# A change to a kernel

A Trainium2 kernel in Tile. Each change is traced through the code before it is run; then its result is given, and at the end why.

## The inputs

From the reference program:

~~~python
D_MODEL = 1024
BATCH = 1
SEQ = 512
DEPTH = 2
POOL_WINDOWS = (2, 4, 8, 16)
POOL_GROUPS = len(POOL_WINDOWS)
POOL_GROUP_DIM = D_MODEL // 8
POOL_DIM = POOL_GROUPS * POOL_GROUP_DIM
POOL_WMAX = max(POOL_WINDOWS)
HEAD_DIM = 64
N_Q_HEADS = D_MODEL // 128
N_KV_HEADS = 2
GQA_GROUP = N_Q_HEADS // N_KV_HEADS
ATTN_DIM = N_Q_HEADS * HEAD_DIM
KV_DIM = N_KV_HEADS * HEAD_DIM
WINDOW = 128
BLOCK = 128
ROPE_THETA = 500000.0
ROT_DIM = HEAD_DIM // 4
N_BRANCHES = 2
IN_DIM = POOL_DIM + ATTN_DIM + 2 * KV_DIM + N_BRANCHES * D_MODEL
D_FF = 2816
EPS = 1e-6
kernel_name = "hybrid_pool_swa_macaron"
_drawn_inputs = setup_inputs
def setup_inputs(seed: int = 0) -> dict:
    key = jax.random.key(seed)
    ks = jax.random.split(key, 17)
    f32 = jnp.float32
    def w(k, shape, fan_in):
        return jax.random.normal(k, shape, f32) * (fan_in ** -0.5)
    def gain(k, shape):
        return 1.0 + 0.05 * jax.random.normal(k, shape, f32)
    L = DEPTH
    return {
        "x": jax.random.normal(ks[0], (BATCH, SEQ, D_MODEL), f32),
        "ln_ffn1": gain(ks[1], (L, D_MODEL)),
        "w_ffn1_gu": w(ks[2], (L, D_MODEL, 2 * D_FF), D_MODEL),
        "w_ffn1_down": w(ks[3], (L, D_FF, D_MODEL), D_FF),
        "ln_mix": gain(ks[4], (L, D_MODEL)),
        "w_in": w(ks[5], (L, D_MODEL, IN_DIM), D_MODEL),
        "pool_w": w(ks[6], (L, POOL_GROUPS, POOL_GROUP_DIM, POOL_GROUP_DIM), POOL_GROUP_DIM),
        "pool_scale": 1.0 + 0.1 * jax.random.normal(ks[7], (L, POOL_DIM), f32),
        "w_pool_branch": w(ks[8], (L, POOL_DIM, D_MODEL), POOL_DIM),
        "q_norm": gain(ks[9], (L, HEAD_DIM)),
        "k_norm": gain(ks[10], (L, HEAD_DIM)),
        "sinks": 0.5 * jax.random.normal(ks[11], (L, N_Q_HEADS), f32),
        "w_attn_branch": w(ks[12], (L, ATTN_DIM, D_MODEL), ATTN_DIM),
        "w_out": w(ks[13], (L, D_MODEL, D_MODEL), D_MODEL),
        "ln_ffn2": gain(ks[14], (L, D_MODEL)),
        "w_ffn2_gu": w(ks[15], (L, D_MODEL, 2 * D_FF), D_MODEL),
        "w_ffn2_down": w(ks[16], (L, D_FF, D_MODEL), D_FF),
    }
def setup_inputs(seed=0):
    import zlib
    import numpy as np
    out = dict(_drawn_inputs(seed))
    spreads = {}
    factors = {'q_norm': 8.0, 'k_norm': 8.0, 'sinks': 49.945}
    for name, (base, spread) in spreads.items():
        noise = np.random.default_rng([zlib.crc32(name.encode()), seed]).standard_normal(out[name].shape)
        drawn = base * np.exp(spread * noise) if base else spread * noise
        out[name] = __import__('jax').numpy.asarray(drawn.astype(out[name].dtype))
    for name, factor in factors.items():
        out[name] = (out[name] * factor).astype(out[name].dtype)
    return out
~~~

## The kernel

This version passes the check below.

~~~python
import math
import numpy as np
import concourse.bass as bass
import concourse.tile as tile
from concourse import mybir
from concourse._compat import with_exitstack
F32 = mybir.dt.float32
F32R = mybir.dt.float32r
BF16 = mybir.dt.bfloat16
I32 = mybir.dt.int32
AF = mybir.ActivationFunctionType
ALU = mybir.AluOpType
AX = mybir.AxisListType
PSUM = bass.MemoryType.PSUM
P = 128
L = 2
S = 512
D = 1024
KT = D // P
FF = 2816
HT = S // 2
ORDER = ("a11", "s2", "s1", "s3", "a12", "s4", "a22")
FIRST = ("a11", "a12", "s2", "s1", "s3", "s4", "a22")
B11, T1, T2, T3, T4, B21, B22 = range(7)
HALVES = (0, 4, 1, 5, 2, 6, 3, 7)
NB = S // P
HQ = 8
HKV = 2
G = 4
HD = 64
ROT = 16
EPS = 1e-6
WIN = (2, 4, 8, 16)
CH = 1024
NEG = -1e30
TB = 6
RING = 16
RAW = 7
HI, LO = 4, 3
WARM = 20
KEYS = (-3,)
NORMS = (-2, -1, 1)
HEADS = ((0, 2, 2), (0, 3, 3), (6, 9, 9), (12, 15, 15))
ATT = tuple(tuple(4 + 3 * n + d for d in (0, 1, 2, 5, 6, 9, 10)) for n in range(8))
POOL = ((-3, -2, 0, 0), (-2, -1, 8, 8), (12, 14, 17, 17), (18, 20, 25, 25))
C_ID = 0
C_LQ = C_ID + P
C_LT = C_LQ + P
C_UT = C_LT + P
C_COS = C_UT + P
C_SIN = C_COS + NB * ROT
C_WC = C_SIN + NB * ROT
C_N = C_WC + 4 * 16
def _consts():
    c = np.zeros((P, C_N), np.float32)
    i = np.arange(P)
    c[:, C_ID:C_ID + P] = np.eye(P)
    c[:, C_LQ:C_LQ + P] = i[None, :] <= i[:, None]
    c[:, C_LT:C_LT + P] = i[:, None] <= i[None, :]
    c[:, C_UT:C_UT + P] = i[:, None] > i[None, :]
    inv = np.float32(500000.0) ** (-np.arange(0, ROT, 2, dtype=np.float32) / np.float32(ROT))
    ang = np.arange(S, dtype=np.float32)[:, None] * inv[None, :].astype(np.float32)
    cos, sin = np.cos(ang).astype(np.float32), np.sin(ang).astype(np.float32)
    cc = np.concatenate([cos, cos], 1).reshape(NB, P, ROT).transpose(1, 0, 2)
    ss = np.concatenate([-sin, sin], 1).reshape(NB, P, ROT).transpose(1, 0, 2)
    c[:, C_COS:C_COS + NB * ROT] = cc.reshape(P, -1)
    c[:, C_SIN:C_SIN + NB * ROT] = ss.reshape(P, -1)
    for g, w in enumerate(WIN):
        t = np.arange(16)
        c[:, C_WC + g * 16:C_WC + (g + 1) * 16] = (w / np.minimum(t + 1, w))[None, :]
    return c
def groups(start):
    g = [(0, (384, 384)), (768, (512, 512)), (1792, (512, 512))]
    return g if start else [g[1], g[0], g[2]]
class InOrder:
    def __init__(self, tc, engine):
        self.tc, self.engine = tc, engine
    def __getattr__(self, name):
        call = getattr(self.engine, name)
        return lambda *args, **kw: self.tc.keep_in_program_order(call(*args, **kw))
class Engines:
    def __init__(self, tc):
        nc = tc.nc
        self.tensor, self.vector, self.scalar, self.gpsimd, self.sync = (
            InOrder(tc, e) for e in (nc.tensor, nc.vector, nc.scalar, nc.gpsimd, nc.sync)
        )
@with_exitstack
def trunk(ctx, tc, xT, consts, vecs, rows, w_g4, w_g3, w_d8, w_d6, w_qkv, w_u, w_pool, w_gate, w_br, w_out, out):
    nc = Engines(tc)
    pool = lambda name, bufs, **kw: ctx.enter_context(tc.tile_pool(name=name, bufs=bufs, **kw))
    wh_, wl_, xl = pool("wh", HI, side="left"), pool("wl", LO, side="left"), pool("xl", 1, side="left")
    cp, rw, xp = pool("cp", 1, side="right"), pool("rw", RAW, side="right"), pool("xp", 1, side="right")
    tp, sp = pool("tp", TB, side="right"), pool("sp", 2, side="right")
    pa = pool("pa", 1, space=PSUM)
    cst = cp.tile([P, C_N], F32, name="cst")
    vec = cp.tile([P, L, 3 * KT + 4], F32, name="vec")
    row = cp.tile([P, L, 2 * HD + HQ], F32, name="row")
    ones = cp.tile([P, P], F32, name="ones")
    x = xp.tile([P, KT, S], F32, name="x")
    nc.scalar.dma_start(out=vec, in_=vecs)
    nc.gpsimd.dma_start(out=row, in_=rows.rearrange("l n -> (l n)").partition_broadcast(P))
    nc.gpsimd.memset(ones, 1.0)
    onesr = cp.tile([P, P], F32R, name="onesr")
    warm = cp.tile([P, 2 * P], BF16, name="warm_in")
    nc.vector.memset(warm, 0.0)
    nc.vector.tensor_copy(out=onesr, in_=ones)
    pw = pa.tile([P, S], F32, name="pt_pv")
    for _ in range(WARM):
        nc.tensor.matmul(pw[:, :2 * P], warm[:, :P], warm, start=True, stop=True)
    nc.scalar.activation(out=sp.tile([P, 1], F32, name="warm"), in_=ones[:, 0:1], func=AF.Silu)
    ident = cst[:, C_ID:C_ID + P]
    def bc(ap, n, where=1):
        return ap.unsqueeze(where).broadcast_to([*ap.shape[:where], n, *ap.shape[where:]])
    def temp(name, dt=F32):
        return tp.tile([P, S], dt, name=name, tag="t")
    def halves(t):
        return t.rearrange("p (i t) -> p i t", t=HT)
    def split(hi, lo, src, scale=None, between=lambda: None):
        if scale is None:
            nc.scalar.copy(out=hi, in_=src)
            between()
            nc.vector.tensor_tensor(out=lo, in0=src, in1=hi.bitcast(F32), op=ALU.subtract)
        else:
            nc.scalar.activation(out=hi, in_=src, func=AF.Copy, scale=scale)
            between()
            nc.vector.scalar_tensor_tensor(
                out=lo, in0=src, scalar=scale, in1=hi.bitcast(F32), op0=ALU.mult, op1=ALU.subtract
            )
    class Weights:
        def __init__(self):
            self.plan, self.loads, self.hi, self.lo = [], [], [], []
            self.at = self.loaded = self.summed = 0
            self.sums = None
            for l in range(L):
                for f in range(2):
                    if f == 1:
                        for kind, src, n in (("u", w_u[l], 2), ("qkv", w_qkv[l], 6), ("u", w_u[l, 2:], 2),
                                             ("gate", w_gate[l], 2 * KT), ("br", w_br[l], KT)):
                            for i in range(n):
                                self.add(kind, CH, src[i])
                        for m in HALVES:
                            self.add("out", CH, w_out[l, m])
                    plain = l == f == 0
                    for gi, (at, group) in enumerate(groups(plain)):
                        for i, n in enumerate(group):
                            w = w_g4[l, f, (at - 768) // 512 + i] if at else w_g3[l, f, i]
                            if plain and gi == i == 0:
                                for j in range(2):
                                    for c in range(4):
                                        self.add("plain", 2 * n, w[j, c])
                            else:
                                self.block(w, 2 * n, FIRST if 2 * gi + i == int(plain) else ORDER)
                        for m in (HALVES if f == 1 and gi == 2 else range(KT)):
                            w = w_d8[l, f, at // 1024, m] if at else w_d6[l, f, m]
                            self.add("dn", sum(group), w)
        def add(self, kind, n, src=None, more=None, of=None):
            c = dict(kind=kind, n=n, src=src, more=more, of=of, uses=2, raw=None)
            self.plan.append(c)
            if src is not None:
                self.loads.append(c)
            return c
        def block(self, w, n, order):
            at, name, first = len(self.plan), {}, len(self.loads)
            src = {"a11": (w[0], None), "s1": (w[1], w[1, 2:]), "s3": (w[0], w[1]), "a12": (w[0, 2:], None),
                   "a22": (w[1, 2:], None), "s2": (None, None), "s4": (None, None)}
            for k in order:
                for c in range(2):
                    s, m = src[k]
                    name[k, c] = self.add(k, n, None if s is None else s[c], None if m is None else m[c])
            for c in range(2):
                name["s2", c]["of"] = name["a11", c], name["s1", c]
                name["s4", c]["of"] = name["s2", c], name["a12", c]
                for k in ("a11", "s1", "a12"):
                    name[k, c]["uses"] += 1
            head = [name[k, c] for k in (("a11", "s1") if order is FIRST else ("s1",)) for c in range(2)]
            rest = [c for c in self.loads[first:] if not any(c is h for h in head)]
            self.loads[first:] = head + rest
        def fetch(self, c, issue=True):
            c["raw"] = rw.tile([P, CH], F32, name="raw")
            self.loaded += 1
            if issue:
                self.issue(c)
        def issue(self, c):
            nc.sync.dma_start(out=c["raw"][:, :c["n"]], in_=c["src"])
            if c["more"] is not None:
                nc.gpsimd.dma_start(out=c["raw"][:, :c["n"]], in_=c["more"], accum_op=ALU.add)
        def load(self):
            while self.loaded < len(self.loads) and (
                self.loaded < RAW or self.loads[self.loaded - RAW]["uses"] == 0
            ):
                self.fetch(self.loads[self.loaded])
        def add_up(self, upto):
            while self.summed < min(upto, len(self.plan)):
                c = self.plan[self.summed]
                if c["of"] is not None:
                    if self.sums is None:
                        return
                    a, b = c["of"]
                    if a["of"] is None:
                        c["raw"] = self.sums.tile([P, CH], F32, name="sums")
                        a["uses"] -= 1
                    else:
                        c["raw"] = a["raw"]
                    n = c["n"]
                    nc.vector.tensor_tensor(
                        out=c["raw"][:, :n], in0=a["raw"][:, :n], in1=b["raw"][:, :n], op=ALU.add
                    )
                    b["uses"] -= 1
                self.summed += 1
        def high(self, upto):
            while len(self.hi) < min(upto, self.summed):
                c = self.plan[len(self.hi)]
                self.hi.append(wh_.tile([P, CH], F32R, name="wh"))
                nc.scalar.copy(out=self.hi[-1][:, :c["n"]], in_=c["raw"][:, :c["n"]])
                c["uses"] -= 1
        def low(self, upto):
            while len(self.lo) < min(upto, len(self.hi)):
                i = len(self.lo)
                c, n = self.plan[i], self.plan[i]["n"]
                self.lo.append(wl_.tile([P, CH], F32R, name="wl"))
                nc.vector.tensor_tensor(
                    out=self.lo[-1][:, :n], in0=c["raw"][:, :n], in1=self.hi[i].bitcast(F32)[:, :n], op=ALU.subtract
                )
                c["uses"] -= 1
        def parts_of_first(self, k):
            c = self.plan[0]
            if k == 0:
                self.hi.append(wh_.tile([P, CH], F32R, name="wh"))
                self.lo.append(wl_.tile([P, CH], F32R, name="wl"))
            cols = slice(k * c["n"] // 2, (k + 1) * c["n"] // 2)
            split(self.hi[0][:, cols], self.lo[0][:, cols], c["raw"][:, cols])
            c["uses"] -= k * 2
        def prep(self):
            self.used += 1
            self.low(self.used + LO)
            self.add_up(self.used + HI + 1)
            self.high(self.used + HI)
            self.low(self.used + LO)
            self.load()
        used = 0
        def take(self, kind):
            c = self.at
            self.at += 1
            assert self.plan[c]["kind"] == kind and c < len(self.lo), (kind, self.plan[c]["kind"])
            return self.hi[c], self.lo[c]
    W = Weights()
    def term(pt, i, n, wh, wl, ah, al):
        nc.tensor.matmul(pt, wh, ah, start=i == 0, stop=False)
        nc.tensor.matmul(pt, wh, al, start=False, stop=False)
        nc.tensor.matmul(pt, wl, ah, start=False, stop=i == n - 1)
    def gemm(pt, terms, hooks={}):
        for i, t in enumerate(terms):
            if i in hooks:
                hooks[i]()
            term(pt, i, len(terms), *t)
    def pairs(w, acts, base=0):
        cols = [slice((base + k) * P, (base + k + 1) * P) for k in range(len(acts))]
        return [(w[0][:, c], w[1][:, c], *a) for c, a in zip(cols, acts)]
    bank = {}
    def mm():
        return bank["mm"].tile([P, S], F32, name="mm")
    def rsqrt(y, v):
        t = sp.tile(list(v.shape), F32, name="rs_t%d" % math.prod(v.shape[1:]))
        nc.vector.tensor_scalar(
            out=y.bitcast(I32), in0=v.bitcast(I32), scalar1=1, scalar2=None, op0=ALU.logical_shift_right
        )
        nc.vector.tensor_scalar(
            out=y.bitcast(I32), in0=y.bitcast(I32), scalar1=-1.0, scalar2=float(0x5F3759DF),
            op0=ALU.mult, op1=ALU.add,
        )
        for _ in range(3):
            nc.vector.tensor_tensor(out=t, in0=y, in1=y, op=ALU.mult)
            nc.vector.scalar_tensor_tensor(out=t, in0=t, scalar=-0.5, in1=v, op0=ALU.mult, op1=ALU.mult)
            nc.vector.scalar_tensor_tensor(out=y, in0=t, scalar=1.5, in1=y, op0=ALU.add, op1=ALU.mult)
    class Norm:
        def __init__(self, gain, halves):
            self.gain, self.halves = gain, halves
            self.acc = None
            self.h = self.rstd = None
        def split(self, k, between=lambda: None):
            g = self.gain[:, k:k + 1]
            if self.h is None:
                self.h = xl.tile([P, 7 * 4 * HT], F32R, name="xgh")
                self.l = xl.tile([P, 7 * 4 * HT], F32R, name="xgl")
                self.spare = [t[:, KT * S:] for t in (self.h, self.l)]
                if self.halves:
                    self.h, self.l = (t.rearrange("p (i k t) -> p i k t", i=7, k=4) for t in (self.h, self.l))
                else:
                    self.h, self.l = (t[:, :KT * S].rearrange("p (k t) -> p k t", k=KT) for t in (self.h, self.l))
            if not self.halves:
                split(self.h[:, k, :], self.l[:, k, :], x[:, k, :], scale=g, between=between)
            elif k < 4:
                split(*self.of(B11, k), halves(x[:, k, :])[:, 0:1, :], scale=g, between=between)
                self.first(k)
            else:
                xg = self.scaled(k)
                bh, bl = self.of(B21, k - 4, 2)
                nc.scalar.copy(out=bh, in_=halves(xg))
                between()
                self.others(k - 4, xg, lambda: nc.vector.tensor_tensor(
                    out=bl, in0=halves(xg), in1=bh.bitcast(F32), op=ALU.subtract
                ))
        def of(self, i, j, n=1):
            return [t[:, i:i + n, j, :] for t in (self.h, self.l)]
        def scaled(self, k):
            xg = temp("xg")
            nc.scalar.activation(out=xg, in_=x[:, k, :], func=AF.Copy, scale=self.gain[:, k:k + 1])
            return xg
        def first(self, j):
            d = temp("d")[:, :HT]
            nc.vector.tensor_tensor(out=d, in0=x[:, j, :HT], in1=x[:, j, HT:], op=ALU.subtract)
            split(*self.of(T1, j), halves(d), scale=self.gain[:, j:j + 1])
        def others(self, j, xg, between=lambda: None):
            t, u = temp("t23"), temp("t4")[:, :HT]
            gj = self.gain[:, j:j + 1]
            nc.vector.scalar_tensor_tensor(
                out=t[:, HT:], in0=x[:, j, HT:], scalar=gj, in1=xg[:, HT:], op0=ALU.mult, op1=ALU.subtract
            )
            nc.vector.scalar_tensor_tensor(
                out=t[:, :HT], in0=x[:, j, :HT], scalar=gj, in1=t[:, HT:], op0=ALU.mult, op1=ALU.subtract
            )
            nc.vector.tensor_tensor(out=u, in0=xg[:, :HT], in1=t[:, :HT], op=ALU.subtract)
            between()
            split(*self.of(T2, j, 2), halves(t))
            split(*self.of(T4, j), halves(u))
        def split_plain(self, k, b12):
            g = self.gain[:, k:k + 1]
            if self.h is None:
                self.h, self.l = (
                    xl.tile([P, 7 * 4 * HT], F32R, name=n).rearrange("p (i k t) -> p i k t", i=7, k=4)
                    for n in ("xgh", "xgl")
                )
            if k < 4:
                split(*self.of(B11, k), halves(x[:, k, :])[:, 0:1, :], scale=g)
                split(*(t[:, k:k + 1, :] for t in b12), halves(x[:, k, :])[:, 1:2, :], scale=g)
            else:
                split(*self.of(B21, k - 4, 2), halves(x[:, k, :]), scale=g)
        def square(self, k):
            if self.acc is None:
                self.acc = xp.tile([P, S], F32, name="ssq")
                nc.scalar.activation(out=self.acc, in_=x[:, k, :], func=AF.Square)
            else:
                sq = temp("sq")
                nc.scalar.activation(out=sq, in_=x[:, k, :], func=AF.Square)
                nc.vector.tensor_tensor(out=self.acc, in0=self.acc, in1=sq, op=ALU.add)
        def sums(self):
            pt = pa.tile([P, S], F32, name="pt_tp")
            for b in range(NB):
                nc.tensor.matmul(
                    pt[:, b:b + 1], self.acc[:, b * P:(b + 1) * P], ones[:, 0:1], start=True, stop=True
                )
            v = sp.tile([P, NB], F32, name="rs_v")
            nc.vector.tensor_scalar(
                out=v, in0=pt[:, :NB], scalar1=1.0 / D, scalar2=EPS, op0=ALU.mult, op1=ALU.add
            )
            self.rstd = xp.tile([P, NB], F32, name="rstd")
            rsqrt(self.rstd, v)
            if self.halves:
                return
            hi, lo = sp.tile([P, NB], F32R, name="rs_h"), sp.tile([P, NB], F32, name="rs_l")
            nc.vector.tensor_copy(out=hi, in_=self.rstd)
            nc.vector.tensor_tensor(out=lo, in0=self.rstd, in1=hi.bitcast(F32), op=ALU.subtract)
            self.diag = [tp.tile([P, NB, P], F32R, name="diag", tag="t") for _ in range(2)]
            for d, r in zip(self.diag, (hi.bitcast(F32), lo)):
                nc.vector.tensor_tensor(out=d, in0=bc(ident, NB), in1=bc(r, P, 2), op=ALU.mult)
        def spread(self):
            pr = pa.tile([P, S], F32, name="pt_pv")
            for i, d in enumerate(self.diag):
                nc.tensor.matmul(pr, onesr, d.rearrange("p b t -> p (b t)"), start=i == 0, stop=i == 1)
            self.R = xp.tile([P, S], F32, name="R")
            nc.scalar.copy(out=self.R, in_=pr)
        def terms(self, w):
            return pairs(w, [(self.h[:, k, :], self.l[:, k, :]) for k in range(KT)])
    @with_exitstack
    def ffn(ctx, nm, nxt, last):
        hp = ctx.enter_context(tc.tile_pool(name="hp", bufs=1, reuse_waits="tile"))
        ep = ctx.enter_context(tc.tile_pool(name="ep", bufs=1, reuse_waits="tile"))
        sums = ctx.enter_context(tc.tile_pool(name="sums", bufs=2, reuse_waits="tile"))
        bank["mm"] = ctx.enter_context(tc.tile_pool(name="pf", bufs=6, space=PSUM, reuse_waits="tile"))
        def open_sums():
            W.sums = sums
            W.low(W.used + LO)
            W.add_up(W.used + HI + 1)
            W.high(W.used + HI)
            W.low(W.used + LO)
            W.load()
        turns = []
        def block(n, base, hid, order):
            pt = {}
            def product(i, b, kind, go):
                first = b not in pt
                if first:
                    pt[b] = [mm()[:, :n] for _ in range(2)]
                for c in range(2):
                    wh, wl = (t[:, :2 * n].rearrange("p (k f) -> p k f", k=2) for t in W.take(kind))
                    for q in range(2):
                        for k in range(2):
                            ah, al = (t[:, i, 2 * c + k, q * P:(q + 1) * P] for t in (nm.h, nm.l))
                            for j, (s, m) in enumerate(((ah, wh), (ah, wl), (al, wh))):
                                nc.tensor.matmul(
                                    pt[b][q], s, m[:, k, :], start=first and c == k == j == 0,
                                    stop=c == k == 1 and j == 2, skip_group_check=True,
                                )
                    if c == 0:
                        W.prep()
                if kind in order[:2]:
                    turn()
                after = go() if go else None
                W.prep()
                if after:
                    after()
            def each(make):
                return [make(q) for q in range(2)]
            new = lambda name: [ep.tile([P, 512], F32, name=f"{name}{q}")[:, :n] for q in range(2)]
            r1, sa, u2, v = {}, {}, {}, {}
            rs = lambda b: nm.rstd[:, b:b + 1]
            def p1():
                r1.update(enumerate(new("r")))
                each(lambda q: nc.scalar.copy(out=r1[q], in_=pt[1][q]))
                if W.sums is None:
                    open_sums()
            def p2():
                if nm.rstd is not None:
                    gate()
            def gate():
                sa.update(enumerate(new("sa")))
                each(lambda q: nc.scalar.activation(out=sa[q], in_=pt[1][q], func=AF.Silu, scale=rs(q)))
            def q6():
                u2.update(enumerate(new("u")))
                each(lambda q: nc.vector.tensor_tensor(out=u2[q], in0=r1[q], in1=pt[2][q], op=ALU.subtract))
                if nm.rstd is None:
                    nm.sums()
                    gate()
            def p5():
                v.update(enumerate(new("v")))
                each(lambda q: nc.vector.tensor_tensor(out=v[q], in0=r1[q], in1=pt[3][q], op=ALU.add))
            def q7():
                each(lambda q: nc.vector.tensor_tensor(out=v[q], in0=pt[2][q], in1=v[q], op=ALU.subtract))
            def p3():
                each(lambda q: nc.vector.tensor_tensor(out=u2[q], in0=u2[q], in1=pt[3][q], op=ALU.add))
                def rest():
                    each(lambda q: nc.scalar.activation(out=u2[q], in_=u2[q], func=AF.Silu, scale=rs(q + 2)))
                    each(lambda q: nc.vector.scalar_tensor_tensor(
                        out=v[q], in0=v[q], scalar=rs(q + 2), in1=u2[q], op0=ALU.mult, op1=ALU.mult
                    ))
                return rest
            def a22():
                each(lambda q: nc.vector.tensor_tensor(out=r1[q], in0=pt[2][q], in1=r1[q], op=ALU.subtract))
                each(lambda q: nc.vector.scalar_tensor_tensor(
                    out=r1[q], in0=r1[q], scalar=rs(q), in1=sa[q], op0=ALU.mult, op1=ALU.mult
                ))
            steps = {"a11": (B11, 1, p1), "s2": (T2, 2, q6), "s1": (T1, 3, p5), "s3": (T3, 2, q7),
                     "a12": (B21, 1, p2), "s4": (B22, 3, p3), "a22": (T4, 2, a22)}
            for kind in order:
                i, b, go = steps[kind]
                product(i, b, kind, go)
            turns.extend((r1[q], q, base, n, hid, q) for q in range(2))
            for q in range(2):
                turned(v[q], q + 2, base, n, hid, q)
        def turned(src, b, base, n, hid, q):
            pt = pa.tile([P, S], F32, name=("pt_tp", "pt_pv")[q])
            for j in range(n // P):
                nc.tensor.transpose(pt[:, j * P:(j + 1) * P], src[:, j * P:(j + 1) * P], ident)
            split(
                *(t[:, base:base + n // P, b * P:(b + 1) * P] for t in hid),
                pt[:, :n].rearrange("p (j t) -> p j t", t=P),
            )
        def turn():
            for t in turns[:2]:
                turned(*t)
            turns[:2] = []
        def plain(n, base, hid):
            b12 = [sums.tile([P, 4 * HT], F32R, name="sums").rearrange("p (k t) -> p k t", k=4) for _ in range(2)]
            pts = [mm()[:, :n] for _ in range(6)]
            for k in range(KT):
                nm.split_plain(k, b12)
                if k < 2:
                    W.parts_of_first(k)
                elif k % 2 == 0:
                    W.high(k // 2 + 1)
                    W.low(k // 2 + 1)
            for k in range(KT):
                nm.square(k)
            combos = [lambda j=j: nm.first(j) for j in range(4)]
            combos += [lambda j=j: nm.others(j, nm.scaled(j + 4)) for j in range(4)]
            act = []
            for j in range(2):
                if j:
                    pts = pts[4:] + [pa.tile([P, S], F32, name=name)[:, :n] for name in ("pt_tp", "pt_pv")]
                for c in range(4):
                    wh, wl = (t[:, :2 * n].rearrange("p (k f) -> p k f", k=2) for t in W.take("plain"))
                    for k in range(2):
                        kt = 2 * c + k
                        for b in range(NB):
                            half = b // 2
                            a = nm.of(B21, kt - 4, 2) if kt >= 4 else (nm.of(B11, kt), [t[:, kt:kt + 1, :] for t in b12])[half]
                            cols = slice(b % 2 * P, (b % 2 + 1) * P)
                            ah, al = (t[:, half if kt >= 4 else 0, cols] for t in a)
                            term(pts[b], kt, KT, ah, al, wh[:, k, :], wl[:, k, :])
                    if j == 0 and c == 2:
                        nm.sums()
                    W.prep()
                    for _ in range(2 if j == c // 2 == 0 else 1):
                        if combos:
                            combos.pop(0)()
                    if j == 0 and c == 3:
                        for b in range(NB):
                            act.append(ep.tile([P, 512], F32, name=("sa0", "sa1", "u0", "u1")[b])[:, :n])
                            nc.scalar.activation(
                                out=act[b], in_=pts[b], func=AF.Silu, scale=nm.rstd[:, b:b + 1]
                            )
            for b in range(NB):
                u = ep.tile([P, 512], F32, name=("r0", "r1", "v0", "v1")[b])[:, :n]
                nc.vector.scalar_tensor_tensor(
                    out=u, in0=pts[b], scalar=nm.rstd[:, b:b + 1], in1=act[b], op0=ALU.mult, op1=ALU.mult
                )
                turns.append((u, b, base, n, hid, b % 2))
        def down(hid, kts, final, ms):
            half = kts // 2
            def part(pd, w, ks):
                for k in ks:
                    cols = slice(k * P, (k + 1) * P)
                    term(pd, k, kts, w[0][:, cols], w[1][:, cols], hid[0][:, k, :], hid[1][:, k, :])
            def done(m, pd):
                nc.vector.scalar_tensor_tensor(
                    out=x[:, m, :], in0=pd, scalar=0.5, in1=x[:, m, :], op0=ALU.mult, op1=ALU.add
                )
                if final and nxt is not None:
                    nxt.split(m, W.prep)
                    nxt.square(m)
                    return
                if final and last:
                    nc.sync.dma_start(out=out[m * P:(m + 1) * P, :], in_=x[:, m, :])
                W.prep()
            begun = []
            for i in range(3):
                begun.append((mm(), W.take("dn")))
                part(*begun[-1], range(half))
                if i == 1:
                    turn()
            for m, b in zip(ms, begun):
                part(*b, range(half, kts))
                done(m, b[0])
            for m in ms[3:]:
                pd = mm()
                part(pd, W.take("dn"), range(kts))
                done(m, pd)
        for gi, (_, group) in enumerate(groups(nm is first)):
            hid = [hp.tile([P, 8, S], F32R, name=n) for n in ("hh", "hl")]
            base = 0
            for i, n in enumerate(group):
                if nm is first and gi == i == 0:
                    plain(n, base, hid)
                else:
                    block(n, base, hid, FIRST if W.sums is None else ORDER)
                base += n // P
            final = gi == 2
            if final:
                W.sums = None
            down(hid, base, final, HALVES if final and nxt is not None and nxt.halves or final and last else list(range(KT)))
    @with_exitstack
    def mix(ctx, l, nm, nxt):
        ap = ctx.enter_context(tc.tile_pool(name="ap", bufs=1, reuse_waits="tile"))
        ah, al = (ap.tile([P, 4, S], F32R, name=n) for n in ("ah", "al"))
        rp = ctx.enter_context(tc.tile_pool(name="rp", bufs=RING, reuse_waits="tile"))
        mp = ctx.enter_context(tc.tile_pool(name="mp", bufs=1, reuse_waits="tile"))
        bank["mm"] = ctx.enter_context(tc.tile_pool(name="ps", bufs=4, space=PSUM, reuse_waits="tile"))
        psc = ctx.enter_context(tc.tile_pool(name="psc", bufs=1, space=PSUM, reuse_waits="tile"))
        gains = row[:, l, 0:HD], row[:, l, HD:2 * HD]
        sinks = row[:, l, 2 * HD:]
        qs = [rp.tile([P, HQ, HD], F32, name="q", tag="r") for _ in range(NB)]
        wph, wpl = (t[:, 4 * S:5 * S] for t in nm.spare)
        us = [rp.tile([P, S], F32, name="u", tag="r") for _ in WIN]
        rs = mp.tile([P, NB, HQ], F32, name="hrs")
        ssq = mp.tile([P, NB, HQ], F32, name="hss")
        qp = ctx.enter_context(tc.tile_pool(name="qp", bufs=2, reuse_waits="tile"))
        qT = {}
        kT = mp.tile([P, S], F32, name="kT")
        ph, pl = (t[:, :4 * S].rearrange("p (k t) -> p k t", k=4) for t in nm.spare)
        kv = mp.tile([P, NB, 4, HD], F32, name="kv")
        nsink = sp.tile([P, HQ], F32, name="nsink")
        nc.vector.tensor_scalar(out=nsink, in0=sinks, scalar1=-1.0, scalar2=None, op0=ALU.mult)
        def pooled(i, pt):
            nc.vector.tensor_tensor(out=us[i], in0=pt, in1=nm.R, op=ALU.mult)
        def window(g):
            w, cur, step = WIN[g], us[g], 1
            while step < w:
                nx = temp("win")
                nc.vector.tensor_copy(out=nx[:, :step], in_=cur[:, :step])
                nc.vector.tensor_tensor(out=nx[:, step:], in0=cur[:, step:], in1=cur[:, :S - step], op=ALU.add)
                cur, step = nx, step * 2
            yield
            nc.vector.tensor_tensor(
                out=cur[:, 0:16], in0=cur[:, 0:16], in1=cst[:, C_WC + g * 16:C_WC + (g + 1) * 16], op=ALU.mult
            )
            d = temp("d")
            nc.vector.scalar_tensor_tensor(
                out=d, in0=cur, scalar=1.0 / w, in1=us[g], op0=ALU.mult, op1=ALU.subtract
            )
            dh, dl = temp("dh", F32R), temp("dl", F32R)
            split(dh, dl, d)
            yield
            pt = mm()
            gemm(pt, [(wph[:, g * P:(g + 1) * P], wpl[:, g * P:(g + 1) * P], dh, dl)])
            yield
            split(ph[:, g, :], pl[:, g, :], pt, scale=vec[:, l, 3 * KT + g:3 * KT + g + 1])
            yield
        def rotate(z, n, cos, sin):
            shape = [*z.shape[:-1], ROT]
            ra = sp.tile(shape, F32, name="ra", tag="ra")
            rb = sp.tile(shape, F32, name="rb", tag="rb")
            nc.vector.tensor_tensor(out=ra, in0=z[..., 0:ROT], in1=cos, op=ALU.mult)
            nc.vector.tensor_tensor(out=rb[..., 0:8], in0=z[..., 8:16], in1=sin[..., 0:8], op=ALU.mult)
            nc.vector.tensor_tensor(out=rb[..., 8:16], in0=z[..., 0:8], in1=sin[..., 8:16], op=ALU.mult)
            nc.vector.tensor_tensor(out=z[..., 0:ROT], in0=ra, in1=rb, op=ALU.add)
        def sums(z, out):
            sq = temp("hsq")[:, :math.prod(out.shape[1:]) * HD].rearrange("p (h d) -> p h d", d=HD)
            nc.scalar.activation(
                out=sq.rearrange("p (b h) d -> p b h d", b=z.shape[1]) if len(z.shape) == 4 else sq, in_=z,
                func=AF.Square,
            )
            nc.vector.tensor_reduce(
                out=out, in_=sq.rearrange("p (b h) d -> p b h d", b=z.shape[1]) if len(z.shape) == 4 else sq,
                axis=AX.X, op=ALU.add,
            )
        def rms(r, s):
            nc.vector.tensor_scalar(out=s, in0=s, scalar1=1.0 / HD, scalar2=EPS, op0=ALU.mult, op1=ALU.add)
            rsqrt(r, s)
        def keys():
            z, s = kv[:, :, 0:HKV, :], sp.tile([P, NB, HKV], F32, name="hsk")
            r = sp.tile([P, NB, HKV], F32, name="hrk")
            sums(z, s)
            rms(r, s)
            nc.vector.tensor_tensor(out=z, in0=z, in1=bc(r, HD, 3), op=ALU.mult)
            nc.vector.tensor_tensor(out=z, in0=z, in1=bc(bc(gains[1], HKV), NB), op=ALU.mult)
            rotate(z, HKV, *(
                bc(cst[:, c:c + NB * ROT].rearrange("p (b d) -> p b d", b=NB), HKV, 2) for c in (C_COS, C_SIN)
            ))
            yield
        def norms():
            for h in range(0, HQ, 4):
                for b in range(NB):
                    sums(qs[b][:, h:h + 4, :], ssq[:, b, h:h + 4])
                yield
            rms(rs, ssq)
            nc.vector.tensor_scalar(out=rs, in0=rs, scalar1=HD ** -0.5, scalar2=None, op0=ALU.mult)
            yield
        def heads(b):
            z = qs[b]
            nc.vector.tensor_tensor(out=z, in0=z, in1=bc(gains[0], HQ), op=ALU.mult)
            rotate(z, HQ, *(bc(cst[:, c + b * ROT:c + (b + 1) * ROT], HQ) for c in (C_COS, C_SIN)))
            yield
            sl = slice(b * P, (b + 1) * P)
            pt = pa.tile([P, S], F32, name="pt_tp")
            for j in range(G):
                nc.tensor.transpose(
                    pt[:, j * P:(j + 1) * P], z[:, 2 * j:2 * j + 2, :].rearrange("p h d -> p (h d)"), ident
                )
            pk = pa.tile([P, S], F32, name="pt_pv")
            nc.tensor.transpose(pk[:, :P], kv[:, b, 0:2, :].rearrange("p h d -> p (h d)"), ident)
            yield
            nc.scalar.copy(out=kT[:, sl], in_=pk[:, :P])
            qT[b] = qp.tile([P, G, P], F32, name="qT")
            nc.scalar.copy(out=qT[b], in_=pt.rearrange("p (j t) -> p j t", j=G))
            yield
        def attend(b, jp):
            js = slice(2 * jp, 2 * jp + 2)
            lo = max(b * P - P, 0)
            sl = slice(b * P, (b + 1) * P)
            group = [slice(h * HD, (h + 1) * HD) for h in range(HKV)]
            sc = psc.tile([P, G, 2 * P], F32, name="sc")
            for j in range(2):
                for h, pr in enumerate(group):
                    nc.tensor.matmul(
                        sc[:, 2 * h + j, (0 if b else P):], qT[b][pr, 2 * jp + j, :], kT[pr, lo:(b + 1) * P],
                        start=True, stop=True,
                    )
            s = sp.tile([P, G, P], F32, name="s")
            if b:
                nc.scalar.copy(out=s, in_=sc[:, :, 0:P])
            else:
                nc.gpsimd.memset(s, NEG)
            yield
            nc.vector.copy_predicated(
                out=s, mask=bc(cst[:, C_LQ:C_LQ + P].bitcast(I32), G), data=sc[:, :, P:]
            )
            four = lambda t: t.rearrange("p (h j) -> p h j", h=HKV)
            m = sp.tile([P, G], F32, name="m")
            nc.vector.tensor_reduce(out=m, in_=s, axis=AX.X, op=ALU.max)
            scale = sp.tile([P, G], F32, name="scale")
            nc.vector.tensor_copy(
                out=four(scale), in_=rs[:, b, 0:HQ].rearrange("p (j h) -> p h j", h=HKV)[:, :, js]
            )
            nm_ = sp.tile([P, G], F32, name="nm")
            nc.vector.scalar_tensor_tensor(out=nm_, in0=m, scalar=-1.0, in1=scale, op0=ALU.mult, op1=ALU.mult)
            nc.vector.tensor_tensor(out=four(nm_), in0=four(nm_), in1=four(nsink)[:, :, js], op=ALU.min)
            es = sp.tile([P, G], F32, name="es")
            nc.vector.tensor_tensor(out=four(es), in0=four(nm_), in1=four(sinks)[:, :, js], op=ALU.add)
            den = sp.tile([P, G], F32, name="den")
            for j in range(G):
                nc.scalar.activation(
                    out=s[:, j, :], in_=s[:, j, :], func=AF.Exp, bias=nm_[:, j:j + 1], scale=scale[:, j:j + 1],
                    accum_out=den[:, j:j + 1],
                )
            nc.scalar.activation(out=es, in_=es, func=AF.Exp)
            yield
            nc.vector.tensor_tensor(out=den, in0=den, in1=es, op=ALU.add)
            nc.vector.reciprocal(out=den, in_=den)
            for j in range(G):
                nc.scalar.activation(out=s[:, j, :], in_=s[:, j, :], func=AF.Copy, scale=den[:, j:j + 1])
            yield
            pt = pa.tile([P, S], F32, name="pt_tp")
            for j in range(G):
                nc.tensor.transpose(pt[:, j * P:(j + 1) * P], s[:, j, :], ident)
            pt = pt.rearrange("p (j t) -> p j t", j=G)
            yield
            p1 = temp("p1").rearrange("p (j t) -> p j t", j=G)
            nc.vector.tensor_tensor(out=p1, in0=pt, in1=bc(cst[:, C_LT:C_LT + P], G), op=ALU.mult)
            if b:
                p0 = temp("p0").rearrange("p (j t) -> p j t", j=G)
                nc.vector.tensor_tensor(out=p0, in0=pt, in1=bc(cst[:, C_UT:C_UT + P], G), op=ALU.mult)
            yield
            pv = pa.tile([P, S], F32, name="pt_pv")
            pairs_of = lambda t, h: t[:, 2 * h:2 * h + 2, :].rearrange("p j t -> p (j t)")
            if b:
                for h, pr in enumerate(group):
                    nc.tensor.matmul(pv[pr, :2 * P], kv[:, b - 1, 2 + h, :], pairs_of(p0, h), start=True, stop=False)
            for h, pr in enumerate(group):
                nc.tensor.matmul(pv[pr, :2 * P], kv[:, b, 2 + h, :], pairs_of(p1, h), start=b == 0, stop=True)
            yield
            split(ah[:, js, sl], al[:, js, sl], pv[:, :2 * P].rearrange("p (j t) -> p j t", j=2))
            yield
        work = [keys(), norms(), *(heads(b) for b in range(NB)), *(attend(n // HKV, n % HKV) for n in range(NB * HKV)),
                *(window(g) for g in range(len(WIN)))]
        beside = {}
        for g, at in zip(work, [KEYS, NORMS, *HEADS, *ATT, *POOL]):
            for t in at:
                beside.setdefault(t, []).append(g)
        def side(t):
            for g in beside.pop(t, ()):
                next(g)
        def tile_of(kind, t, evac):
            pt = mm()
            gemm(pt, nm.terms(W.take(kind)), {KT // 2: lambda: side(2 * t)})
            evac(pt)
            W.prep()
            side(2 * t + 1)
        late = []
        for i in range(2):
            late.append(mm())
            gemm(late[i], nm.terms(W.take("u")))
            if i == 0:
                nm.sums()
            W.prep()
        for base, n in ((-1, 2), (0, 2), (4, 2)):
            sc = psc.tile([P, G, 2 * P], F32, name="sc")
            pts = mm()[:, :256], mm()[:, :256], sc[:, 0, :], sc[:, 2, :]
            for c in range(n):
                w = W.take("qkv")
                for b in range(NB):
                    for k in range(4):
                        kt, rows, cols = 4 * c + k, slice(b * P, (b + 1) * P), slice(k * 256, (k + 1) * 256)
                        term(pts[b], kt, KT, nm.h[:, kt, rows], nm.l[:, kt, rows], w[0][:, cols], w[1][:, cols])
                    if base < 0 and c == 0 and b == 1:
                        nm.spread()
                        for i in range(2):
                            pooled(i, late[i])
                if c == 0:
                    W.prep()
                if base < 0 and c == 0:
                    praw = temp("praw")
                    nc.sync.dma_start(out=praw, in_=w_pool[l])
            for b in range(NB):
                nc.scalar.activation(
                    out=(kv[:, b] if base < 0 else qs[b][:, base:base + 4, :]).rearrange("p h d -> p (h d)"),
                    in_=pts[b], func=AF.Copy, scale=nm.rstd[:, b:b + 1],
                )
            W.prep()
            if base < 0:
                split(wph, wpl, praw)
            side(base // 4 - 2)
        z = []
        for i in range(2):
            tile_of("u", i, lambda pt: pooled(2 + i, pt))
        for i in range(2 * KT):
            z.append(rp.tile([P, S], F32, name="z", tag="r"))
            tile_of(
                "gate", 2 + i, lambda pt: nc.vector.tensor_tensor(out=z[-1], in0=pt, in1=nm.R, op=ALU.mult)
            )
        assert not beside
        y = []
        for m in range(KT):
            w = W.take("br")
            pts = mm(), mm()
            for i, (th, tl) in enumerate(((ph, pl), (ah, al))):
                gemm(pts[i], pairs(w, [(th[:, k, :], tl[:, k, :]) for k in range(4)], 4 * i))
            for k in (2 * m, 2 * m + 1):
                nc.scalar.activation(out=z[k], in_=z[k], func=AF.Sigmoid)
            t0, t1 = temp("g"), temp("u")
            nc.vector.tensor_tensor(out=t0, in0=pts[0], in1=z[2 * m], op=ALU.mult)
            nc.vector.tensor_tensor(out=t1, in0=pts[1], in1=z[2 * m + 1], op=ALU.mult)
            nc.vector.tensor_tensor(out=t1, in0=t1, in1=t0, op=ALU.add)
            y.append((rp.tile([P, S], F32R, name="yh", tag="r"), rp.tile([P, S], F32R, name="yl", tag="r")))
            split(*y[-1], t1)
            W.prep()
        for m in HALVES:
            pt = mm()
            gemm(pt, pairs(W.take("out"), y))
            nc.vector.tensor_tensor(out=x[:, m, :], in0=pt, in1=x[:, m, :], op=ALU.add)
            nxt.split(m, W.prep)
            nxt.square(m)
    gain = lambda l, i: vec[:, l, i * KT:(i + 1) * KT]
    nm = first = Norm(gain(0, 0), True)
    for c in W.loads[:RAW]:
        W.fetch(c, False)
    loads = iter(W.loads[1:RAW])
    for k in range(KT):
        nc.sync.dma_start(out=x[:, k, :], in_=xT[k * P:(k + 1) * P, :])
        if k < 2:
            c = W.loads[0]
            cols = slice(k * c["n"] // 2, (k + 1) * c["n"] // 2)
            nc.sync.dma_start(out=c["raw"][:, cols], in_=c["src"][:, cols])
        elif k % 2 == 0:
            W.issue(next(loads))
    for c in loads:
        W.issue(c)
    nc.scalar.dma_start(out=cst, in_=consts)
    W.add_up(HI + 1)
    for l in range(L):
        nxt = Norm(gain(l, 1), False)
        ffn(nm, nxt, False)
        nm, nxt = nxt, Norm(gain(l, 2), True)
        mix(l, nm, nxt)
        nm, nxt = nxt, (Norm(gain(l + 1, 0), True) if l + 1 < L else None)
        ffn(nm, nxt, l + 1 == L)
        nm = nxt
def _tiles(w):
    k, f = w.shape
    return w.reshape(k // P, P, f // P, P).transpose(2, 1, 0, 3)
def _pack(i):
    f32 = lambda a: np.asarray(a, dtype=np.float32)
    i = {k: f32(v) for k, v in i.items()}
    g = {}
    g["xT"] = np.ascontiguousarray(i["x"][0].T)
    g["consts"] = _consts()
    col = lambda v: v.reshape(-1, P).T
    g["vecs"] = np.ascontiguousarray(np.stack([
        np.concatenate([col(i["ln_ffn1"][l]), col(i["ln_mix"][l]), col(i["ln_ffn2"][l]), col(i["pool_scale"][l])], 1)
        for l in range(L)], 1))
    g["rows"] = np.stack([
        np.concatenate([i["q_norm"][l], i["k_norm"][l], i["sinks"][l]])
        for l in range(L)])
    g4, g3, d8, d6 = [], [], [], []
    for l in range(L):
        for f in ("ffn1", "ffn2"):
            w = i[f"w_{f}_gu"][l].reshape(KT // 2, 2, P, 2, FF).transpose(3, 0, 2, 1, 4)
            g3.append(np.stack([w[..., a:a + 384].reshape(2, 4, P, 768) for a in range(0, 768, 384)]))
            g4.append(np.stack([w[..., a:a + 512].reshape(2, 4, P, 1024) for a in range(768, FF, 512)]))
            d = _tiles(i[f"w_{f}_down"][l])
            d6.append(d[:, :, :6].reshape(KT, P, 6 * P))
            d8.append(np.stack([d[:, :, a:a + 8].reshape(KT, P, 8 * P) for a in (6, 14)]))
    g["w_g4"], g["w_g3"], g["w_d8"], g["w_d6"] = (
        np.stack(a).reshape(L, 2, *a[0].shape) for a in (g4, g3, d8, d6))
    qkv, u, gate, br, wo = [], [], [], [], []
    for l in range(L):
        w = i["w_in"][l]
        wu, wq, wkv, wg = w[:, :512], w[:, 512:1024], w[:, 1024:1280], w[:, 1280:]
        wq = wq.reshape(D, HKV, G, HD).transpose(0, 2, 1, 3).reshape(D, 512)
        qkv.append(np.stack([
            a.reshape(2, 4, P, 256).transpose(0, 2, 1, 3).reshape(2, P, CH) for a in (wkv, wq[:, :256], wq[:, 256:])]).reshape(6, P, CH))
        u.append(_tiles(wu).reshape(4, P, CH))
        t = _tiles(wg).reshape(2, KT, P, D)
        gate.append(t.transpose(1, 0, 2, 3).reshape(2 * KT, P, CH))
        a = _tiles(i["w_pool_branch"][l]).reshape(KT, P, 512)
        b = i["w_attn_branch"][l].reshape(HKV, G, HD, D).transpose(1, 0, 2, 3).reshape(512, D)
        b = _tiles(b).reshape(KT, P, 512)
        br.append(np.concatenate([a, b], 2))
        wo.append(_tiles(i["w_out"][l]).reshape(KT, P, CH))
    g["w_qkv"], g["w_u"], g["w_gate"] = np.stack(qkv), np.stack(u), np.stack(gate)
    g["w_pool"] = i["pool_w"].transpose(0, 2, 1, 3).reshape(L, P, 4 * P)
    g["w_br"], g["w_out"] = np.stack(br), np.stack(wo)
    return {k: np.ascontiguousarray(v) for k, v in g.items()}
_ORDER = ["xT", "consts", "vecs", "rows", "w_g4", "w_g3", "w_d8", "w_d6", "w_qkv", "w_u", "w_pool", "w_gate", "w_br", "w_out"]
def kernel(**inputs):
    import concourse.bacc as bacc
    from concourse.bass_utils import run_bass_kernel_spmd
    arrays = _pack(inputs)
    nc = bacc.Bacc("TRN2", target_bir_lowering=False, num_devices=1, dynamic_dma_scratch_size=8192)
    args = [
        nc.dram_tensor(f"in_{n}", arrays[n].shape, mybir.dt.from_np(arrays[n].dtype), kind="ExternalInput").ap()
        for n in _ORDER
    ]
    out = nc.dram_tensor("out_xT", (D, S), F32, kind="ExternalOutput").ap()
    with tile.TileContext(nc) as tc:
        trunk(tc, *args, out)
    r = run_bass_kernel_spmd(nc, [{f"in_{n}": arrays[n] for n in _ORDER}], core_ids=[0])
    return np.ascontiguousarray(r.results[0]["out_xT"].T)[None]
~~~

## The check

Each version is built for the chip and then run in the instruction-level simulator with its race detector on. The run must end, and the outputs must be finite and agree with the reference within bounds. A version can fail by a data race, a semaphore race, a deadlock, NaN or inf, wrong values, a read of memory that it has not written, or a refusal by the build. The simulator fills memory that was never written with NaN and refuses most reads of bytes that still belong to an earlier tile. Tile gives a tile its slot at its first write; tiles of one tag take their slots in the order in which the code first writes them, while other ready work may be reordered; a deadlock over slots is found when the kernel is built.

## Change 1, to the kernel above

~~~diff
--- before.py
+++ after.py
@@ -19,6 +19,7 @@
 KT = D // P
 FF = 2816
 HT = S // 2
+HR = P // 2
 ORDER = ("a11", "s2", "s1", "s3", "a12", "s4", "a22")
 FIRST = ("a11", "a12", "s2", "s1", "s3", "s4", "a22")
 B11, T1, T2, T3, T4, B21, B22 = range(7)
@@ -393,13 +394,14 @@
                     pt[b] = [mm()[:, :n] for _ in range(2)]
                 for c in range(2):
                     wh, wl = (t[:, :2 * n].rearrange("p (k f) -> p k f", k=2) for t in W.take(kind))
-                    for q in range(2):
-                        for k in range(2):
-                            ah, al = (t[:, i, 2 * c + k, q * P:(q + 1) * P] for t in (nm.h, nm.l))
-                            for j, (s, m) in enumerate(((ah, wh), (ah, wl), (al, wh))):
+                    for k in range(2):
+                        for j, (a, m) in enumerate(((nm.h, wh), (nm.h, wl), (nm.l, wh))):
+                            for t, (q, r) in enumerate(((0, 0), (1, 1), (1, 0), (0, 1))):
+                                rows = slice(r * HR, (r + 1) * HR)
                                 nc.tensor.matmul(
-                                    pt[b][q], s, m[:, k, :], start=first and c == k == j == 0,
-                                    stop=c == k == 1 and j == 2, skip_group_check=True,
+                                    pt[b][q], a[rows, i, 2 * c + k, q * P:(q + 1) * P], m[rows, k, :],
+                                    start=first and c == k == j == 0 and t < 2,
+                                    stop=c == k == 1 and j == 2 and t >= 2, skip_group_check=True,
                                 )
                     if c == 0:
                         W.prep()
~~~

### Trace

1. The diff hunk by hunk.
Hunk one adds the constant `HR = P // 2`, which is 64. It allocates nothing.
Hunk two replaces the inner loops of `product` inside `block`. Each matmul with 128 contraction rows becomes two matmuls with 64 rows, from partitions 0-63 and 64-127 of `nm.h`/`nm.l` and of the weights. The loop nest becomes k, j, then four (q, r) pairs. The outputs are still `pt[b][q]`, from the `mm` tag of pool `pf`. The start and stop conditions now use t. No pool, tag, DMA or weight count changes.

2. Names and scopes. `q`, `r`, `t`, `a`, `m` and `rows` are locals of `product`. The t in `(t[:, :2 * n]... for t in W.take(kind))` belongs to its generator, and `wh, wl` are unpacked before the new t is bound. The outer `row` tile and the outer `rows` argument are not used in `product`. `turn()`, `go()` and `W.prep()` take none of these names. No name is broken.

3. Shapes and operand legality. With n = 512, `a[rows, i, 2 * c + k, q * P:(q + 1) * P]` is [64, 128] F32R and `m[rows, k, :]` is [64, 512] F32R. Both start at partition 0 for r = 0 and at partition 64 for r = 1. The output is [128, 512] F32, one 2 KiB bank. With n = 384 it is 1536 bytes, still inside one bank. The row position follows from the operands' start partition, and 64 is allowed. `qT[b][pr, ...]` with `kT[pr, ...]` in `attend` has the same 64-row form. The operands are legal.

4. Are all bytes read already written? The 64-row slices together make the same 128 rows as before. `Norm.split`, `first` and `others` write all P partitions of `nm.h`/`nm.l`, and `high`/`low` write all P partitions of the weights. Nothing new is read.

5. Are the sums still complete? For one c, k, j, q = 0 gets r = 0 at t = 0 and r = 1 at t = 3; q = 1 gets r = 1 at t = 1 and r = 0 at t = 2. Each output therefore gets both halves once. Per output there are 2 × 2 × 3 × 2 = 24 matmuls of 64 rows, equal to the former 12 of 128 rows.

6. Does a start flag clear a partial sum? On the first visit of b, with c = k = j = 0, start is set for t = 0, which is (0, 0) into `pt[b][0]`, and for t = 1, which is (1, 1) into `pt[b][1]`. These are the first writes of two different banks. t = 2 and t = 3 have start false and accumulate. A later product into the same b has first false and never starts. Stop falls on t = 2 and t = 3 with c = k = 1 and j = 2, the last writes of each bank in program order. As arithmetic in program order, the group is sound.

7. Are two writes from different row tiles into one bank ever next to each other? Call `pt[b][0]` bank A and `pt[b][1]` bank B; `mm()` gives each its own one-bank tile. The first trip, c = k = j = 0, issues:
 - t = 0: rows 0-63 into A
 - t = 1: rows 64-127 into B
 - t = 2: rows 0-63 into B
 - t = 3: rows 64-127 into A

 t = 0 and t = 1 use different rows and different banks, so their overlap is harmless. t = 2 uses the rows of t = 0 but the bank of t = 1. The array need only release rows 0-63 before t = 2 enters, and t = 1 holds rows 64-127.

8. Do in-order starts and completions keep t = 1 and t = 2 apart? The Trainium skill, on TensorE matmul, says that matmuls on distinct row groups run concurrently, a few ns apart in start, and that starts and ends are in program order. Let a matmul stream for T and the issue offset be d. Then t = 0 takes rows 0-63 over [0, T], and t = 1 takes rows 64-127 over [d, T + d]. t = 2 enters at about T and writes B, while t = 1 is still writing B until T + d. The end order holds, but the intervals overlap. Ordered ends are not exclusive use of a bank.

9. Does the next trip have the same form? At j = 1, t = 0 again takes rows 0-63 into A, right after t = 3 took rows 64-127 into A. Rows 0-63 are released by t = 2 at about 2T, while t = 3 runs to 2T + d. Bank A meets the same overlap. A middle trip, c = 0, k = 1, j = 1, has the same two adjacencies: t = 1 to t = 2 on B, and the previous t = 3 to t = 0 on A. The last, c = k = 1, j = 2, has them too. Alternating q and r removes the clash within a pair and places one at each pair boundary.

10. Does anything in the code or in Tile order these pairs? Between them, within one c, there is only the inner loop: no evacuation, no instruction of another engine, no wait. `InOrder` applies `keep_in_program_order`, which concerns issue order. Tile gives two TensorE instructions queue order only, and that does not cover row tiles. Nor is the shared destination an ordering: the Trainium skill, on PSUM, warns that different row tiles may not access one bank at the same time, that the instruction set does not prevent it, and that software must synchronise. It reports PSUM_COLLISION for such writes at four or more columns per matmul; here there are 384 or 512 columns on all four quadrants. The suspicion therefore stands.

11. Is `attend` an example of the same access? `sc` is [P, 4, 256] F32, 4096 bytes, two banks. h = 0 writes indices 0 and 1, in the first bank, and h = 1 writes indices 2 and 3, in the second. Each row tile there keeps a bank of its own, so it lends no cover to the new code. The `pv` matmuls divide output columns of the array, not contraction rows.

12. Remaining places. `plain` runs the first group with full 128-row matmuls, and `down` does likewise. The first changed product is the first `block` of layer 0's first ffn, `i = 1` of group 0 with n = 384. `W.take` and `W.prep` are called as often as before, so slots and weight order hold and no deadlock is introduced. `p1`, `gate` and the others read `pt` after all its writers, through Tile's dependencies.

13. Weighing. The arithmetic, flags and operands close. The fault is two unordered TensorE writes from row tiles 0 and 64 into one PSUM bank, t = 1 against t = 2 and t = 3 against the next t = 0, present in every trip of every block. It depends on no schedule choice, since these matmuls are adjacent in program order. A race detector that knows row tiles should report a PSUM bank conflict at the first block. The remaining doubt is whether the detector treats TensorE program order as sufficient, in which case the sums come out right.

Verdict before the run: it fails with a data race (chance of passing: 10 in 100).

### Result

The version failed with a data race.

~~~text
PsumBankConflict: PSUM bank conflict (core 0): PE WRITE(mm_570) and the earlier PE WRITE(mm_570) both use PSUM bank 7, partitions 0-31, and nothing orders them: the earlier instruction is PE instruction #238 and engine PE is only synchronized with PE instructions through #164. PSUM collision: two Tensor Engine matmuls from different row tiles (stationary operands at SBUF partitions 64 and 0, tiling mode 64x128) write the same PSUM bank quadrant (partitions 0-127 and 0-127) without ordering. The PE array runs different row tiles of one tiling mode concurrently; on trn2 this is NRT error 1004 (PSUM_COLLISION) at 4 or more fp32 columns per matmul and silently wrong sums at 1-2 columns.
Prior Instruction I-572 :  PE Matmult out=[dt.float32@mm_570_set:[[512, 128], [1, 384]]] in=[dt.float32r@wh_450_set+65536:[[1024, 64], [1, 384]], dt.float32r@xgh_163_set+458880:[[7168, 64], [1, 128]]] start_tensor_calc=True stop_tensor_calc=False tile_size=(64, 128) tile_position=(64, 0) 
Current Instruction I-573 :  PE Matmult out=[dt.float32@mm_570_set:[[512, 128], [1, 384]]] in=[dt.float32r@wh_450_set:[[1024, 64], [1, 384]], dt.float32r@xgh_163_set+128:[[7168, 64], [1, 128]]] start_tensor_calc=False stop_tensor_calc=False tile_size=(64, 128) tile_position=(0, 0) 
~~~

## Trying a fix

Steps 7 to 10 found this: I-572 is t = 1 (rows 64-127) and I-573 is t = 2 (rows 0-63), both into mm_570, bank 7. The repair here puts a real wait at every swap of row tile within a bank; six `mm` banks leave none to duplicate.

~~~diff
--- before.py
+++ after.py
@@ -395,13 +395,18 @@
                 for c in range(2):
                     wh, wl = (t[:, :2 * n].rearrange("p (k f) -> p k f", k=2) for t in W.take(kind))
-                    for k in range(2):
-                        for j, (a, m) in enumerate(((nm.h, wh), (nm.h, wl), (nm.l, wh))):
-                            for t, (q, r) in enumerate(((0, 0), (1, 1), (1, 0), (0, 1))):
-                                rows = slice(r * HR, (r + 1) * HR)
-                                nc.tensor.matmul(
-                                    pt[b][q], a[rows, i, 2 * c + k, q * P:(q + 1) * P], m[rows, k, :],
-                                    start=first and c == k == j == 0 and t < 2,
-                                    stop=c == k == 1 and j == 2 and t >= 2, skip_group_check=True,
-                                )
+                    for p in range(2):
+                        for k in range(2):
+                            for j, (a, m) in enumerate(((nm.h, wh), (nm.h, wl), (nm.l, wh))):
+                                for q in range(2):
+                                    r = q ^ p ^ c
+                                    rows = slice(r * HR, (r + 1) * HR)
+                                    nc.tensor.matmul(
+                                        pt[b][q], a[rows, i, 2 * c + k, q * P:(q + 1) * P], m[rows, k, :],
+                                        start=first and c == p == k == j == 0,
+                                        stop=k == 1 and j == 2, skip_group_check=True,
+                                    )
+                        if p == 0:
+                            for q in range(2):
+                                nc.vector.tensor_copy(out=warm[:, q:q + 1], in_=pt[b][q][:, 0:1])
                     if c == 0:
                         W.prep()
~~~

Each phase keeps one row tile per bank. The VectorE copy reads both banks between phases, so the swapped writes wait for it. The XOR with c makes c = 1 start where c = 0 ended, and every product start and end alike, so no other swap occurs. Each output still gets 24 matmuls. `warm` costs no space. The risk is that the detector does not carry the order through VectorE, or objects to the mid-group read; that is less likely than a pass. Chance of passing: 85 in 100.

The patched version passed the check.

The pass shows that the check accepts the order through VectorE with a partial sum in the bank; each such read comes after a matmul that carries `stop`, so a read before any stop flag was not tried. The patch was not run on a chip. The patch cures the fault: between the phases each bank's swapped writes wait for a read of that bank. It keeps the 64-row tiles and their pairing on different banks, and gives up overlap across one swap per weight tile. The other matmuls of the kernel needed no mending.

## Why change 1 failed

The rule is the Trainium skill's, on PSUM: different row tiles may not access one bank at the same time, and software must keep them apart. Before the change each matmul in `product` used all 128 rows, so there was one row tile and TensorE queue order was enough.

A chip would be harmed: the skill page measured error 1004 for such writes at four or more columns. This kernel on a chip: not run.

The trace in hindsight. The forecast before the first run was right. Steps 7, 8 and 10 decided it.

Step 12 says "`plain` runs the first group": it runs only the block with `gi == i == 0`, 384 of that group's 768 columns; the step's own next words say so.

Step 12 also says that `p1`, `gate` and the others read `pt` after all its writers. `p1` reads `pt[1]` after a11, and a12 writes it again later; `q6`, `p5` and `q7` likewise read banks that later products write. Tile orders each such read against the writes on both sides.

Step 13 has the pair of t = 3 and the next t = 0 "present in every trip of every block": after a product's last trip the next product may use another b (a12 on b = 1, then s2 on b = 2), hence other banks. The t = 1 to t = 2 pair is in every trip.

Step 6 calls the stop writes "the last writes of each bank in program order": they are the last of each product, and a bank that several products share, as a11 and a12 share b = 1, is written again later.

The result settles the doubt whether the detector accepts TensorE program order: between different row tiles of one tiling mode that write the same PSUM bank quadrant it does not. In the patched version both kinds of swap are gone but one per c, and that one has the VectorE read between its two sides.

To carry over. When a matmul's contraction is split into row tiles, list the matmuls with their row tile, PSUM bank and output partitions, including across loop trips. Row tiles of one tiling mode whose outputs share partition quadrants need separate banks, or a wait for the earlier row tile's writes to complete (or an explicit drain) before a different row tile writes the bank, as here through a VectorE read. TensorE queue order does not separate writes of different row tiles of one tiling mode to the same PSUM bank quadrant.
